# A change to a kernel

A Trainium2 kernel in raw Bass. Each change is traced through the code before it is run; then its result is given, and at the end why.

## The inputs

From the reference program:

~~~python
D_MODEL = 1024
BATCH = 1
SEQ = 1024
DEPTH = 2
HEAD_DIM = 64
N_MIXERS = 2
A_Q_HEADS = 16
A_KV_HEADS = 4
A_HALF_WINDOW = 128
B_GROUPS = ((128, 1), (512, 4), (2048, 16))
B_Q_HEADS = 8
B_KV_HEADS = 2
D_FF = -(-8 * D_MODEL // (3 * 256)) * 256
A_QKV = (A_Q_HEADS + 2 * A_KV_HEADS) * HEAD_DIM
B_QKV = len(B_GROUPS) * (B_Q_HEADS + 2 * B_KV_HEADS) * HEAD_DIM
A_OUT = A_Q_HEADS * HEAD_DIM
B_OUT = B_Q_HEADS * HEAD_DIM
N_A_LAYERS = (DEPTH + 1) // 2
N_B_LAYERS = DEPTH // 2
RMS_EPS = 1e-6
NEG = -1e30
DEPTH_2 = 1
MIX_WIDTH = D_MODEL
SSM_WIDTH = MIX_WIDTH // 2
CONV_WIDTH = MIX_WIDTH - SSM_WIDTH
SSM_GROUP = 16
SSM_N_GROUPS = SSM_WIDTH // SSM_GROUP
SSM_STATE = 64
CONV_HEAD_DIM = 64
CONV_N_HEADS = CONV_WIDTH // CONV_HEAD_DIM
CONV_K = 3
DT_MIN = 0.001
DT_MAX = 0.1
EPS = 1e-6
IN_COLS = 2 * SSM_WIDTH + 4 * CONV_WIDTH
_drawn_inputs = setup_inputs
def setup_inputs(seed=0):
    out = dict(first_inputs(seed))
    for name, value in second_inputs(seed + 1).items():
        if name != "x":
            out[name + "_2"] = value
    return out
def setup_inputs(seed=0):
    import zlib
    import numpy as np
    out = dict(_drawn_inputs(seed))
    spreads = {}
    factors = {'norm_mix': 4.277,
     'a_sink': 62.376,
     'norm_gain_2': 3.372,
     'ssm_a_re_2': 64.0,
     'ssm_a_im_2': 49.672,
     'ssm_log_dt_2': 51.712,
     'ssm_b_re_2': 64.0,
     'ssm_b_im_2': 64.0,
     'ssm_c_re_2': 64.0,
     'ssm_c_im_2': 64.0,
     'ssm_d_2': 3.426,
     'b_glu_2': 200.0,
     'final_norm_gain_2': 23.882}
    for name, (base, spread) in spreads.items():
        noise = np.random.default_rng([zlib.crc32(name.encode()), seed]).standard_normal(out[name].shape)
        drawn = base * np.exp(spread * noise) if base else spread * noise
        out[name] = jnp.asarray(drawn.astype(out[name].dtype))
    for name, factor in factors.items():
        out[name] = (out[name] * factor).astype(out[name].dtype)
    return out
~~~

## The kernel

This version passes the check below. Parts that the changes do not touch are left out, as marked.

~~~python
from contextlib import ExitStack
import concourse.bass as bass
import numpy as np
from concourse import mybir
F32 = mybir.dt.float32
F32R = mybir.dt.float32r
ALU = mybir.AluOpType
ACT = mybir.ActivationFunctionType
P = 128
D = 1024
S = 1024
KC = D // P
ST = S // P
HALF = 512
DH = 64
# ... lines 16 to 22 left out
NG, GC, NS = 32, 16, 64
NP = NG // 2
TB = 8
NB = S // TB
# ... lines 27 to 30 left out
        self.layer, self.head, self.group, self.dil = layer, head, group, dil
        self.chunks = chunks
        self.first = first
# ... lines 34 to 52 left out
    def add(self, name, d, frees=1, readies=1):
        self.used[d] += readies
        self.of[name] = (d, self.used[d], self.freed[d])
        self.freed[d] += frees
# ... lines 57 to 62 left out
        self.last, self.dmas, self.of = [None] * 3, [0] * 3, {}
    def add(self, name, s, last, dmas=1):
        self.dmas[s] += dmas
        self.of[name] = (s, self.last[s], 16 * self.dmas[s])
        self.last[s] = last
    def block(self, name, counts, lasts):
        self.of[name] = (list(self.last), list(self.dmas))
        self.last = list(lasts)
# ... lines 71 to 108 left out
def plan_accumulators():
    use = Ledger()
    def norm(n):
        use.add(("norm sum", n), 3)
        use.add(("norm spread", n), 2, frees=0)
    for k in range(KC):
# ... lines 115 to 121 stand in the diff
    use.block(("mix", 1), [0] * 4, [0] * 4)
# ... lines 123 to 129 stand in the diff
    use.add(("r spread",), 3)
    for j, w in CONVS:
        use.add(("conv", j, w), w)
        if (j, w) == (0, 3):
            use.add(("c^T",), 3)
    for e in range(2):
        use.add(("z", e), e)
    for what in ("lag", "win"):
        for d in range(4):
            use.add((what, d), 2 + d % 2)
    for e in range(2, 4):
        use.add(("z", e), e)
    for e in range(4):
        use.add(("u", e), e, frees=2)
    for n, e in enumerate(HALVES):
        use.add(("u^T", e), n)
    for h in range(2):
        use.add(("w re", h), 0)
        use.add(("w im", h), 1)
    for n in range(3):
        use.add(("out conv", n), 2 + n % 2)
    for what in ("y", "y^T"):
        for e, d in zip(HALVES, (3, 2, 0, 1)):
            use.add((what, e), d)
    use.add(("out conv", 3), 3)
    for e in range(4):
        use.add(("glu", e), (2, 0, 1, 3)[e])
    for n, m in enumerate(OUT_TURN):
        use.add(("out", m), n % 3)
    use.add(("x spread",), 3)
    use.add(("norm sum", 6), 3)
    for t in range(ST):
        use.add(("store", t), t % 4)
    return use.of
# ... lines 164 to 171 left out
LAST_SPLITS = [name for name, _ in TILES]
MIX_TILES = [[(what, u) for u in us for what in ("kv", "q0", "q1")] for us in (range(4), range(4, 10))]
SPLITS = MIX_TILES[0] + [("wo", 0, m) for m in range(KC)] + MIX_TILES[1] + [("wo", 1, n) for n in range(4)] + LAST_SPLITS
def norm_turn(n):
    return min(n, 4) - 1
# ... lines 177 to 194 left out
    for n, (name, last) in enumerate(TILES):
        s.add(name, (n + 1) % 3, last)
    return s.of
def two_blocks_kernel(nc, x, x_rows, c, ada_tiles, columns, ffn_w_in, ffn_w_out, a_tiles, a_w_out, a_sink,
                      b_tiles, b_w_out, w_in_2, ssm_a_re_2, ssm_a_im_2, ssm_log_dt_2,
                      ssm_b_re_2, ssm_b_im_2, ssm_c_re_2, ssm_c_im_2, ssm_d_2, w_glu_2, w_out_2, out):
    UNITS = units()
    ACC, WTS = plan_accumulators(), plan_weights()
    ctx = ExitStack()
    with ctx:
        def sb(name, shape, dt=F32):
            return ctx.enter_context(nc.sbuf_tensor(name, shape, dt))
        def sem(name):
            return ctx.enter_context(nc.semaphore(name))
        with ExitStack() as parts:
            def part(name, shape):
                return parts.enter_context(nc.sbuf_tensor(name, shape, F32R))
# ... lines 212 to 221 left out
        xT = sb("xT", [P, KC, S])
        wpair = [sb(f"wpair{s}", [P, 2048]) for s in range(3)]
        arena_words = 28928
        arena = sb("arena", [P, arena_words])
# ... lines 226 to 228 left out
        mod = sb("mod", [P, 2, 48])
# ... lines 230 to 240 left out
        psum = ctx.enter_context(nc.psum_tensor("psum", [P, 4096], F32))
        acc = [psum[:, 1024 * d:1024 * d + 1024] for d in range(4)]
        ADA_B, COND, GAINS, B_GLU, CONV_W = 0, 96, 104, 160, 164
# ... lines 244 to 251 left out
        for layer, (n_out, width, keys, vals) in enumerate(((8, 384, S, 8), (12, 256, S + P, 9))):
# ... lines 253 to 286 left out
        o_low = [first_eight, first_eight[0:4]]
        o_high = [[gate_place[:, k, :] for k in range(2)] + [w_high_flat[:, S * k:S * k + S] for k in (2, 0, 1, 3, 4, 5)], first_eight[4:8]]
# ... lines 289 to 351 left out
        z_re, z_im, s_cos, s_sin, a_r, a_i = (small() for _ in range(6))
        in_r, in_i, mag, mag8 = (small() for _ in range(4))
        dt, angle, den, inv, st0, st1, st2, st3 = (small() for _ in range(8))
# ... lines 355 to 358 left out
        x_landed = [sem(f"x_landed{t}") for t in range(ST)]
# ... lines 360 to 364 left out
        acc_ready = [sem(f"acc_ready{d}") for d in range(4)]
        acc_free = [sem(f"acc_free{d}") for d in range(4)]
        ada_landed = [sem(f"ada_landed{b}") for b in range(3)]
        ada_first = [sem(f"ada_first{k}") for k in range(KC)]
        ada_dots = sem("ada_dots")
        ada_read = sem("ada_read")
        dve_step = sem("dve_step")
# ... lines 372 to 377 stand in the diff
        h_ready = sem("h_ready")
        x_ready = sem("x_ready")
        o_high_ready = sem("o_high_ready")
        share_high_ready = sem("share_high_ready")
        share_split = sem("share_split")
        pick_step = sem("pick_step")
# ... lines 384 to 486 left out
        def read_by(last):
# ... lines 488 to 495 left out
            d, number = acc_number(last)
# ... lines 497 to 503 left out
        def squared(n, k):
            return last_squares[k] if n == 6 else hT[:, k, :]
# ... lines 506 to 537 left out
        def _(sp):
            def into(name):
                s, last, _ = WTS[name]
                if last:
                    done, number = read_by(last)
                    sp.wait_ge(done, number)
                return wpair[s], w_landed[s]
            def load(name, rows, k):
                w, landed = into(name)
                sp.dma_start(w[:, :].rearrange("p (k n) -> p k n", k=k), rows).then_inc(landed, 16)
            def load_tile(name, rows, k):
                w, landed = into(name)
                sp.dma_start(w[:, 0:1024].rearrange("p (k n) -> p k n", k=k), rows).then_inc(landed, 16)
# ... lines 551 to 554 left out
            def load_steps(f, following):
                lasts, _ = WTS[("ffn", f)]
# ... lines 557 to 587 left out
                done, number = read_by(lasts[1])
# ... lines 589 to 591 left out
                done, number = read_by(lasts[0])
# ... lines 593 to 624 left out
                load_tile(("wo", 0, m), wo_rows[0][:, :, P * m:P * m + P], KC)
            done, number = read_by(("q1", 3))
# ... lines 627 to 631 left out
                load_tile(("wo", 0, m), wo_rows[0][:, :, P * m:P * m + P], KC)
# ... lines 633 to 641 left out
                load_tile(("wo", 1, n), wo_rows[1][:, :, 256 * n:256 * n + 256], 4)
            done, number = read_by(("q1", 9))
# ... lines 644 to 646 left out
            load_tile(("wo", 1, 3), wo_rows[1][:, :, 768:1024], 4)
# ... lines 648 to 665 left out
            done, number = read_by(("u", 3))
# ... lines 667 to 673 left out
            d, number = acc_number(("y", 3))
# ... lines 675 to 677 left out
            d, number = acc_number(("y^T", 3))
# ... lines 679 to 686 left out
            for t in range(ST):
                d, _, freed = ACC[("store", t)]
# ... lines 689 to 692 left out
        def _(pool):
# ... lines 694 to 771 left out
            for q in range(2):
                rows, groups = slice(NS * q, NS * q + NS), slice(NP * q, NP * q + NP)
                pool.dma_start(are[rows, :], ssm_a_re_2[0, groups].rearrange("c s -> s c"), allow_slow_non_contiguous=True).then_inc(ssm_landed, 16)
                pool.dma_start(aim[rows, :], ssm_a_im_2[0, groups].rearrange("c s -> s c"), allow_slow_non_contiguous=True).then_inc(ssm_landed, 16)
                pool.dma_start(ldt[rows, :], ssm_log_dt_2[:, groups].to_broadcast([NS, NP])).then_inc(ssm_landed, 16)
            for at in (0, 32):
                pool.dma_start(d_in[at:at + GC, :], ssm_d_2[0].rearrange("g h -> h g"), allow_slow_non_contiguous=True).then_inc(ssm_landed, 16)
            for r, (b_ap, c_ap) in enumerate(((ssm_b_re_2, ssm_c_re_2), (ssm_b_im_2, ssm_c_im_2))):
                for q in range(2):
                    rows = slice(NS * q, NS * q + NS)
                    pool.dma_start(b_raw[rows, r], b_ap[0, NP * q:NP * q + NP].rearrange("c s h -> s c h")).then_inc(ssm_landed, 16)
                    for n in range(2):
                        eight = c_ap[0, NP * q + 8 * n:NP * q + 8 * n + 8]
                        pool.dma_start(c_raw[:, r, n, rows], eight.rearrange("c h s -> (c h) s")).then_inc(ssm_landed, 16)
# ... lines 786 to 859 left out
            pool.wait_ge(acc_free[3], ACC[("stats",)][2] + 1)
# ... lines 861 to 865 left out
            pool.wait_ge(acc_free[3], ACC[("c^T",)][2] + 1)
# ... lines 867 to 885 left out
        def _(pe):
            def take(name):
                d, number, freed = ACC[name]
                if freed:
                    pe.wait_ge(acc_free[d], freed)
                return acc[d], acc_ready[d]
            def weights(name):
                s, _, landed = WTS[name]
                pe.wait_ge(w_landed[s], landed)
                return wpair[s]
            def dense(dst, chunks, w, src, first=True, last=True):
                for n, k in enumerate(chunks):
                    for t in range(2):
# ... lines 899 to 911 stand in the diff
                return mm
            def spare_products(n, dst=psum[:, 3584:3840]):
                for _ in range(n):
# ... lines 915 to 923 stand in the diff
                    return
                dst, ready = take(("norm spread", n))
                spare_products(3)
                pe.wait_ge(rstd_ready, n + 1)
                for t in range(ST):
                    mm = nc.tensor.matmul(dst[:, P * t:P * t + P], rst[:, n, 4, t:t + 1].to_broadcast([P, P]), ident[:, :], start=True, stop=True)
                mm.then_inc(ready, 1)
                spare_products(8)
            def tile_of(name, k):
                pe.wait_ge(tile_split, SPLITS.index(name) + 1)
                _, high, low = tile_parts(name)
                return (v.rearrange("p (k n) -> p k n", k=k) for v in (high, low))
            def project(u, slot):
                for i in range(3 * slot, 3 * slot + 3):
                    if i == 28:
                        turn_values(u)
                    what, half, use, k = piece_of(u, i)
                    if k == 0:
                        pe.wait_ge(proj_free[half], bank_use(half, use, u))
                    project_chunk(u, what, half, k, psum[:, HALF * half:HALF * half + HALF])
            def project_chunk(u, what, half, k, dst):
                high, low = tile_of((what, u), KC)
                rows = slice(HALF * half, HALF * half + HALF)
                nc.tensor.matmul(dst, high[:, k, :], hT_high[:, k, rows], start=k == 0, stop=False)
                nc.tensor.matmul(dst, high[:, k, :], h_low_mix[:, k, rows], start=False, stop=False)
                mm = nc.tensor.matmul(dst, low[:, k, :], hT_high[:, k, rows], start=False, stop=k == KC - 1)
                if k == KC - 1:
                    mm.then_inc(proj_ready[half], 1)
            def project_first(u):
                for k in range(KC):
# ... lines 954 to 956 left out
                    pe.wait_ge(h_ready, KC * 2 * UNITS[u].layer + k + 1)
# ... lines 958 to 965 left out
            def turn_x(k):
                dst, ready = take(("xn", k))
                pe.wait_ge(scaled_ready, ST)
# ... lines 969 to 981 left out
            def scores(t, pair):
# ... lines 983 to 990 left out
                for h in (2 * pair, 2 * pair + 1):
# ... lines 992 to 997 left out
                    rows = slice(DH * (h % 2), DH * (h % 2) + DH)
                    nc.tensor.matmul(score_place(t, h)[:, lo:hi], lay["q"][rows, u % 2, h // 2, P * n:P * n + P],
                                     lay["k"][rows, u % 2, key + lo:key + hi], start=True, stop=True).then_inc(scores_ready, 1)
# ... lines 1001 to 1026 left out
            def attention(first, last):
                if first:
                    _, freed = ACC[("mix", UNITS[first].layer)]
                    for d in range(2):
                        pe.wait_ge(acc_free[d], freed[d])
# ... lines 1032 to 1051 left out
            def first_output(chunks):
                dst, ready = take(("wo", 0, 0)) if 0 in chunks else (acc[0], acc_ready[0])
                high, low = tile_of(("wo", 0, 0), KC)
                mm = split_products(dst, chunks, lambda k: high[:, k, :], lambda k: low[:, k, :], lambda k: o_high[0][k], lambda k: o_low[0][k],
                                    lambda k: pe.wait_ge(o_split, k + 1), 0 in chunks, KC - 1 in chunks)
                if KC - 1 in chunks:
                    mm.then_inc(ready, 1)
            def feed(l, f):
                _, freed = ACC[("ffn", l)]
                def by_chunk(ap):
                    return ap.rearrange("p (k n) -> p k n", k=4)
                def first_step():
                    for d in range(4):
                        if freed[d]:
                            pe.wait_ge(acc_free[d], freed[d])
# ... lines 1067 to 1084 left out
                def with_h(s, name, operand, dst, first, half):
                    rows = slice(HALF * half, HALF * half + HALF)
# ... lines 1087 to 1089 left out
                def down(s, b, ms, first=False, places=(0, 1) * 4):
                    for m in ms:
# ... lines 1092 to 1102 left out
                        for n, (w, src) in enumerate(((high, hid_high_at[b]), (low, hid_high_at[b]), (high, hid_low_at[b]))):
                            if m == 0 and n == 2:
                                pe.wait_ge(hid_parts, s + (STEPS * f + 1))
                            for t in range(2):
                                mm = nc.tensor.matmul(dst[:, HALF * t:HALF * t + HALF], w, src[:, t, :], start=n == 0, stop=n == 2)
# ... lines 1108 to 1145 left out
                step(STEPS - 1, 0, last=True)
                down(STEPS - 1, 2, range(KC), places=LAST_PLACES)
            pe.wait_ge(const_ready, 2)
            attention(0, 4)
            pe.wait_ge(const_ready, 6)
            def project_o(layer, m, chunks, tile, at):
# ... lines 1152 to 1159 stand in the diff
            norm(1)
            feed(0, 0)
            norm(2)
            attention(4, 10)
            pe.wait_ge(lse_ready, 3)
            for g, dil in enumerate((1, 4, 16)):
                dst, ready = take(("lse", g))
                for n in range(ST):
                    rows = arena[:, 12288 + 64 * g + 8 * n:12288 + 64 * g + 8 * n + 32]
                    for q in range(4):
# ... lines 1170 to 1180 left out
                        mm = nc.tensor.matmul(dst[32 * q:32 * q + 32, at:at + size], rows, cols, start=True, stop=True, tile_position=(0, 32 * q))
                mm.then_inc(ready, 1)
            spare_products(14)
            def alpha(m, g):
# ... lines 1185 to 1189 left out
                for n, q in enumerate((0, 2, 1, 3)):
                    if n > 1:
                        pe.wait_ge(pick_step, 4 * turn + n - 1)
                    part, dst = slice(32 * q, 32 * q + 32), place[:, 256 * q:256 * q + 256]
# ... lines 1194 to 1196 left out
            def early_o(n, k):
                if k == 0:
                    early[n] = take(("wo", 1, n))
                dst, ready = early[n]
                pe.wait_ge(o_split, KC + k + 1)
                high, low = tile_of(("wo", 1, n // 2), 4)
                cols = slice(P * (n % 2), P * (n % 2) + P)
# ... lines 1204 to 1224 left out
            def project_h(name, wait=None):
                dst, ready = take(name)
                high, low = tile_of(name, KC)
                split_products(dst, range(KC), lambda k: high[:, k, :], lambda k: low[:, k, :], lambda k: hT_high[:, k, :],
                               lambda k: h_low_mix[:, k, :], wait).then_inc(ready, 1)
# ... lines 1230 to 1265 left out
            def lag_pair(d, k, r):
                for q in range(2):
                    rows, cc = slice(NS * q, NS * q + NS), 4 * d + k
# ... lines 1269 to 1271 left out
            def z_with_lags(e):
                dst, ready = take(("z", e))
                high, low = tile_of(("z", e), KC)
                for k in range(KC):
                    mm = split_products(dst, [k], lambda k: high[:, k, :], lambda k: low[:, k, :], lambda k: hT_high[:, k, :],
                                        lambda k: h_low_mix[:, k, :], None, k == 0, k == KC - 1)
                    for n in (8 * e + k,) if e == 0 else (8 + 2 * k, 9 + 2 * k) if k < 4 else ():
# ... lines 1279 to 1282 left out
                        if n % 4 == 3:
                            pair.then_inc(acc_ready[2 + n // 4 % 2], 1)
# ... lines 1285 to 1297 left out
            for n in range(4):
                high, low = tile_of(("u", n), 2)
                pairs = [(k, d) for k in (2 * n, 2 * n + 1) for d in range(4)]
                for k, d in pairs if n < 3 else sorted(pairs, key=lambda kd: kd[1]):
# ... lines 1302 to 1308 left out
                    if k == KC - 1:
                        mm.then_inc(acc_ready[d], 1)
                if n < 3:
                    mm.then_inc(u_step, 1)
            for d in range(4):
                pe.wait_ge(acc_free[d], ACC[("u", d)][2] + 2)
# ... lines 1315 to 1329 left out
            for h in range(2):
                for d in (h, 2 + h):
                    pe.wait_ge(acc_free[ACC[("u^T", d)][0]], ACC[("u^T", d)][2] + 1)
# ... lines 1333 to 1342 left out
            def y_near(d):
                dst, _ = take(("y", d))
# ... lines 1345 to 1348 left out
            def y_far(ds, r):
                for k in range(8):
                    for d in ds:
                        q, cc = divmod(8 * d + k, NP)
                        rows = slice(NS * q, NS * q + NS)
                        mm = nc.tensor.matmul(acc[ACC[("y", d)][0]][:, P * k:P * k + P], s_prev[rows, r, cc, :], cpow[rows, r, cc, 1:TB + 1, :],
                                              start=False, stop=k % 4 == 3 and r == 1)
                        if k == 7 and r == 1:
                            mm.then_inc(acc_ready[ACC[("y", d)][0]], 1)
# ... lines 1358 to 1386 left out
            def out_part(m, conv):
# ... lines 1388 to 1393 left out
                mm = split_products(dst, range(4, 8) if conv else range(4), lambda k: high[:, k, :], lambda k: low[:, k, :],
# ... lines 1395 to 1397 left out
            def out_ssm(m):
                dst, ready = take(("out", m))
                high, low = tile_of(("out ssm", m // 2), 4)
                cols = slice(P * (m % 2), P * (m % 2) + P)
                split_products(dst, range(4), lambda k: high[:, k, cols], lambda k: low[:, k, cols], lambda k: y_high[4 + k],
# ... lines 1403 to 1421 left out
            for t in range(ST):
# ... lines 1423 to 1427 left out
        def _(act):
            def ready(name):
                d, number = ACC[name][:2]
                act.wait_ge(acc_ready[d], number)
                return acc[d]
            def copied(name):
                d, _, freed = ACC[name]
                act.wait_ge(acc_free[d], freed + 1)
            def copy(dst, name, src=None, scale=1.0):
                a = ready(name)
# ... lines 1438 to 1445 stand in the diff
                    tile_highs(("q0", 4))
                act.wait_ge(acc_free[3], ACC[("norm sum", n)][2] + 1)
                nc.scalar.activation(dev[:, n, :], var[:, n, :], ACT.Sqrt).then_inc(dev_ready, 1)
                if n in (1, 3):
                    first_highs(n // 2)
                l, at = n // 2, 24 * (n % 2)
                for k in range(KC):
                    act.wait_ge(scaled, KC * (n - 1) + k + 1)
                    whole = h_whole if n % 2 else h_whole_mix
                    shift = mod[:, l, at + k:at + k + 1]
                    ins = nc.scalar.activation(hT_high[:, k, :], whole[:, k, :], ACT.Identity, bias=shift)
                    if n in (1, 3):
                        if k >= 4:
                            nc.scalar.activation(token_raw["T4"][:, k - 4, :], whole[:, k, 0:HALF], ACT.Identity, bias=shift)
                        ins = nc.scalar.activation(token_raw["T3" if k < 4 else "T2"][:, k % 4, :], whole[:, k, HALF:S], ACT.Identity, bias=shift)
                    ins.then_inc(shifted, 1)
            def first_highs(f):
                d, number = acc_number(("wo", f, KC - 1))
                act.wait_ge(acc_ready[d], number)
# ... lines 1465 to 1471 left out
            def feed(f, following):
# ... lines 1473 to 1546 left out
                for t in range(2):
                    nc.scalar.activation(gate_half[:, t, :], acc[0][:, HALF * t:HALF * t + HALF], ACT.Silu).then_inc(gate_ready, 1)
# ... lines 1549 to 1561 left out
            def tile_highs(name):
                s, _, landed = WTS[name]
                whole, high, _ = tile_parts(name)
# ... lines 1565 to 1585 left out
            def turned_copy(t):
# ... lines 1587 to 1591 left out
                nc.scalar.activation(LAY[UNITS[u].layer]["pt"][:, t % 2, 0:cols], psum[:, 2048:2048 + cols], ACT.Copy).then_inc(pt_read, 1)
# ... lines 1593 to 1619 left out
            def o_highs(layer, k):
                nc.scalar.activation(o_high[layer][k], LAY[layer]["oT"][:, k, :], ACT.Copy).then_inc(o_high_ready, 1)
# ... lines 1622 to 1637 left out
            for k in range(KC):
                act.wait_ge(gg_ready, k + 1)
                a = ready(("xn", k))
                nc.scalar.activation(xT[:, k, :], a, ACT.Identity, bias=mod[:, 0, k:k + 1], scale=gain[:, 0, k:k + 1]).then_inc(
                    acc_free[ACC[("xn", k)][0]], 1)
                copied(("xn", k))
                nc.scalar.activation(hT_high[:, k, :], xT[:, k, :], ACT.Copy).then_inc(shifted, 1)
# ... lines 1645 to 1653 left out
            tile_highs(("wo", 0, 2))
            norm(1, lambda k: copied(("wo", 0, k)), lambda k: tile_highs(("wo", 0, k + 3)) if k + 3 < KC else None)
# ... lines 1656 to 1666 left out
            for m in range(4):
                act.wait_ge(mixed, m + 1)
                nc.scalar.activation(o_high[1][m], LAY[1]["oT"][:, m, :], ACT.Copy).then_inc(o_high_ready, 1)
            norm(3, lambda k: copied(("wo", 1, k)), lambda k: tile_highs(("wo", 1, 3)) if k == 2 else None)
# ... lines 1671 to 1673 left out
            for k in range(KC):
                ffn_done(1, k)
                nc.scalar.activation(hT_high[:, k, :], xT[:, k, :], ACT.Copy, scale=gain[:, 5, k:k + 1]).then_inc(gained, 1)
                nc.scalar.activation(squares_a[:, k, :], xT[:, k, :], ACT.Square).then_inc(sq_a, 1)
# ... lines 1678 to 1685 left out
            act.wait_ge(acc_free[3], ACC[("stats",)][2] + 1)
# ... lines 1687 to 1716 left out
            for d in range(4):
                nc.scalar.activation(u_blk[:, 2 * d], ready(("u", d))[:, 0:HALF].rearrange("p (g h) -> p g h", g=NG),
                                     ACT.Copy, scale=r_token[:, 2 * d:2 * d + 1]).then_inc(acc_free[d], 1)
# ... lines 1720 to 1724 left out
            def gelu(d):
                src = ready(("y", d)).rearrange("p (g j h) -> p j g h", g=8, j=TB)
                nc.scalar.activation(y_blk[:, :, P * d:P * d + P].rearrange("p j (g h) -> p j g h", g=8), src,
                                     ACT.Gelu_apprx_tanh).then_inc(acc_free[ACC[("y", d)][0]], 1)
# ... lines 1729 to 1758 left out
            for n, m in enumerate(OUT_TURN):
# ... lines 1760 to 1762 left out
                nc.scalar.activation(squared(6, n), x_last[m], ACT.Square).then_inc(squares, 1)
                if n in (1, 3, 4):
                    tile_highs({1: ("out ssm", 1), 3: ("out", 6), 4: ("out", 7)}[n])
            act.wait_ge(acc_free[3], ACC[("norm sum", 6)][2] + 1)
            nc.scalar.activation(dev[:, 6, :], var[:, 6, :], ACT.Sqrt).then_inc(dev_ready, 1)
            act.wait_ge(rstd_ready, 6)
            for t in range(0, ST, 2):
                copy(arena[:, S * t:S * t + S], ("store", t), None, rst[:, 6, 4, t:t + 1])
        @block.vector
        def _(dve):
            steps = [0]
            def after(ins):
                steps[0] += 1
                ins.then_inc(dve_step, 1)
                dve.wait_ge(dve_step, steps[0])
            def ready(name):
                d, number = ACC[name][:2]
                dve.wait_ge(acc_ready[d], number)
                return acc[d]
            def copied(name):
                d, _, freed = ACC[name]
                dve.wait_ge(acc_free[d], freed + 1)
            def free(name):
                return acc_free[ACC[name][0]]
# ... lines 1787 to 1792 left out
            def piece(m):
                l, first = (0, 16 + 2 * m) if m < 16 else (1, 2 * m - 32)
                dve.wait_ge(ada_landed[2], 16 * (m + 1))
                for b in range(2):
                    ins = modulation(ada_mid[:, b], mod[:, l, first + b:first + b + 1], vec[:, 48 * l + first + b:48 * l + first + b + 1])
                ins.then_inc(ada_read, 1)
            def second_piece(k):
                dve.wait_ge(ada_landed[k % 2], 16 * (k // 2 + 1))
                modulation(ada_ffn[k % 2], mod[:, 1, 8 + k:9 + k], vec[:, 56 + k:57 + k]).then_inc(ada_read, 1)
            def late_piece(m):
                dve.wait_ge(ada_landed[0], 16 * (m + 5))
                modulation(ada_late, mod[:, 1, 16 + m:17 + m], vec[:, 64 + m:65 + m], cond_late).then_inc(ada_read, 1)
            def sum_squares(n, k):
                if k > 0:
# ... lines 1807 to 1813 stand in the diff
                    first_lows(n // 2, FIRST_TURN[0:2])
                if n == 2:
                    tile_lows(("q0", 4))
                normalise(n)
            def deviations(n):
                sum_squares(n, KC - 1)
                a = ready(("norm sum", n))
                nc.vector.tensor_scalar(var[:, n, :], a[:, 0:ST], 1.0 / D, EPS, ALU.mult, ALU.add).then_inc(acc_free[3], 1)
# ... lines 1822 to 1832 left out
            def normalise(n):
# ... lines 1834 to 1838 left out
                if n < 4:
                    l, at = n // 2, 24 * (n % 2) + 8
                    after(nc.vector.scalar_tensor_tensor(gain[:, n, :], mod[:, l, at:at + 8], 1.0, g, ALU.add, ALU.mult))
# ... lines 1842 to 1844 left out
                def low(k):
# ... lines 1846 to 1851 left out
                    v, shift = (h_whole if n % 2 else h_whole_mix)[:, k, :], mod[:, n // 2, at:at + 1]
                    nc.vector.scalar_tensor_tensor((h_low if n % 2 else h_low_mix)[:, k, :], v, shift, as_f32(hT_high[:, k, :]), ALU.add, ALU.subtract).then_inc(h_ready, 1)
                for k in range(KC):
                    dst = h_whole if n % 2 else h_whole_mix
                    nc.vector.scalar_tensor_tensor(dst[:, k, :], xT[:, k, :], gain[:, n, k:k + 1], spread, ALU.mult, ALU.mult).then_inc(scaled, 1)
                    if n in (1, 3) and k < 4:
                        dve.wait_ge(scaled, KC * (n - 1) + k + 1)
                        nc.vector.tensor_tensor(token_raw["T1"][:, k, :], dst[:, k, HALF:S], dst[:, k, 0:HALF], ALU.subtract).then_inc(token_made, 1)
# ... lines 1860 to 1868 left out
            def feed(l, f):
# ... lines 1870 to 1899 left out
                def add_down(s, m, src=None):
                    dve.wait_ge(down_done, 8 * s + (176 * f + m + 1))
                    nc.vector.scalar_tensor_tensor(xT[:, m, :], acc[m % 2] if src is None else src, mod[:, l, 40 + m:41 + m], xT[:, m, :], ALU.mult, ALU.add).then_inc(down_added, 1)
                def add(s, name, dst, x, y, product):
                    dve.wait_ge(product_done, product_number(f, s, product))
                    nc.vector.tensor_tensor(dst, x, y, ALU.add).then_inc(product_added, 1)
# ... lines 1906 to 2034 left out
            def values(u):
# ... lines 2036 to 2040 left out
                nc.vector.tensor_copy(v[:, 0:ST, :].rearrange("p n d -> p (n d)"), psum[:, 0:HALF]).then_inc(proj_free[0], 1)
# ... lines 2042 to 2070 left out
            def normalised(t):
# ... lines 2072 to 2076 left out
                total = stat_l[:, ti, :]
                if a.layer == 0:
                    total = stat_s[:, t, 2, :]
                    after(nc.vector.tensor_tensor(total, stat_l[:, t, :], stat_s[:, t, 1, :], ALU.add))
                after(nc.vector.reciprocal(stat_i[:, ti, :], total))
                for h in range(4):
                    s = s_place(t)[:, h, lo:hi]
                    ins = nc.vector.tensor_scalar(s, s, stat_i[:, ti, h:h + 1], None, ALU.mult)
                ins.then_inc(p_ready, 1)
            def outputs(t):
# ... lines 2087 to 2090 left out
                dst, rows = lay["oT"][:, m:m + 2, :], psum[:, 3584:3840].rearrange("p (m q) -> p m q", m=2)
# ... lines 2092 to 2095 left out
                else:
                    dst = dst.rearrange("p m (a r) -> p m r a", r=16)[:, :, 2 * n:2 * n + 2, :]
                    rows = rows.rearrange("p m (r a) -> p m r a", r=2)
                nc.vector.tensor_copy(dst, rows).then_inc(o_read, 1)
# ... lines 2100 to 2134 left out
            def o_lows(layer, k):
                dve.wait_ge(o_high_ready, KC * layer + k + 1)
                nc.vector.tensor_tensor(o_low[layer][k], LAY[layer]["oT"][:, k, :], as_f32(o_high[layer][k]), ALU.subtract).then_inc(o_split, 1)
            def add_product(name, k, g):
                a = ready(name)
                ins = nc.vector.scalar_tensor_tensor(xT[:, k, :], a, g, xT[:, k, :], ALU.mult, ALU.add)
                ins.then_inc(free(name), 1)
            def gained_low(k):
                dve.wait_ge(sq_a, k + 1)
                dve.wait_ge(x_spilled[k], 16)
                nc.vector.scalar_tensor_tensor(h_low_mix[:, k, :], xT[:, k, :], gain[:, 5, k:k + 1], as_f32(hT_high[:, k, :]),
# ... lines 2146 to 2153 left out
            dve.wait_ge(x_squared, ST)
# ... lines 2155 to 2158 left out
            for t in range(4, ST):
                nc.vector.tensor_scalar(scaled_ident[:, t, :], ident[:, :], rst[:, 0, 4, t:t + 1], None, ALU.mult).then_inc(scaled_ready, 1)
            dve.wait_ge(cond_ready, 1)
            def first_low(k):
                dve.wait_ge(shifted, k + 1)
                nc.vector.tensor_tensor(h_low_mix[:, k, :], xT[:, k, :], as_f32(hT_high[:, k, :]), ALU.subtract).then_inc(h_ready, 1)
            for k in range(KC):
                dve.wait_ge(ada_first[k], 16)
                for b in range(2):
                    at = KC * b + k
                    modulation(ada_start[:, k % 6, b], mod[:, 0, at:at + 1], vec[:, at:at + 1]).then_inc(ada_dots, 1)
                dve.wait_ge(ada_dots, 2 * k + 2)
                nc.vector.scalar_tensor_tensor(gain[:, 0, k:k + 1], mod[:, 0, KC + k:KC + k + 1], 1.0, vec[:, GAINS + k:GAINS + k + 1],
# ... lines 2172 to 2178 left out
            first_low(KC - 1)
            dve.wait_ge(small_landed, 16)
            attention(0, 4)
            for k in range(3, KC):
                o_lows(0, k)
# ... lines 2184 to 2190 stand in the diff
                    tile_lows(("wo", 0, k + 3))
# ... lines 2192 to 2197 stand in the diff
            attention(4, 10)
            dve.wait_ge(log_ready, 1)
            for g in range(3):
                nc.vector.tensor_tensor(lse[:, g].rearrange("p n (j h) -> p j n h", j=2), loglen[:, 2 * g:2 * g + 2],
                                        stat_n[:, 16 * g:16 * g + 16, :].rearrange("p (j n) h -> p j n h", j=2), ALU.subtract).then_inc(lse_ready, 1)
            for g, dil in enumerate((1, 4, 16)):
# ... lines 2204 to 2224 left out
                        o_lows(1, m - 1)
                dve.wait_ge(alpha_read, 3 * m + 3)
                after(nc.vector.tensor_tensor(mix_tmp[:, 3], mix_tmp[:, 0], mix_tmp[:, 1], ALU.add))
                nc.vector.tensor_tensor(LAY[1]["oT"][:, m, :], mix_tmp[:, 3], mix_tmp[:, 2], ALU.add).then_inc(mixed, 1)
                dve.wait_ge(mixed, m + 1)
# ... lines 2230 to 2240 stand in the diff
                gained_low(k)
            tile_lows(LAST_SPLITS[2])
            for k in range(KC):
                total, weight = squares_b[:, 0, :], gain[:, 4, k:k + 1]
                if k == 0:
                    nc.vector.tensor_scalar(total, squares_a[:, 0, :], weight, None, ALU.mult).then_inc(sum_b, 1)
                else:
                    dve.wait_ge(sum_b, k)
                    nc.vector.scalar_tensor_tensor(total, squares_a[:, k, :], weight, total, ALU.mult, ALU.add).then_inc(sum_b, 1)
# ... lines 2250 to 2256 left out
            nc.vector.tensor_scalar(var[:, 4, :], sums[:, 0:ST], 1.0 / D, EPS, ALU.mult, ALU.add)
            nc.vector.tensor_scalar(mean_b[:, :], sums[:, ST:2 * ST], 1.0 / D, None, ALU.mult).then_inc(acc_free[3], 1)
            dve.wait_ge(acc_free[3], ACC[("stats",)][2] + 1)
# ... lines 2260 to 2270 left out
            nc.vector.tensor_copy(r_tile.rearrange("p (b i) -> p i b", i=TB), spread.rearrange("p (i b) -> p i b", i=TB)).then_inc(acc_free[3], 1)
# ... lines 2272 to 2274 left out
            for j in range(4):
# ... lines 2276 to 2281 left out
                else:
                    nc.vector.tensor_tensor(conv_y, ready(("conv", j, 0)), r_squared, ALU.mult).then_inc(acc_free[0], 1)
                    tile_lows(LAST_SPLITS[4 * j + 3])
                    copied(("conv", j, 0))
                nc.vector.tensor_tensor(conv_v[:, 2:2 + S], conv_y, ready(("conv", j, 1)), ALU.mult).then_inc(acc_free[1], 1)
# ... lines 2287 to 2291 left out
                nc.vector.tensor_tensor(conv_y, conv_y, ready(("conv", j, 2)), ALU.mult).then_inc(acc_free[2], 1)
                tile_lows(LAST_SPLITS[4 * j + 5])
                nc.vector.tensor_tensor(conv_v[:, 2:2 + S], ready(("conv", j, 3)), r_tile, ALU.mult).then_inc(acc_free[3], 1)
# ... lines 2295 to 2303 left out
                if j == 0:
                    c_rows = ready(("c^T",))[:, 0:512].rearrange("p (r c h) -> p r c h", r=2, c=NP)
                    nc.vector.tensor_copy(cpow[:, 0, :, 0, :], c_rows[:, 0]).then_inc(c_ready, 1)
                    nc.vector.tensor_scalar(cpow[:, 1, :, 0, :], c_rows[:, 1], -1.0, None, ALU.mult).then_inc(acc_free[3], 1)
            dve.wait_ge(conv_ready, 4)
            def z_out(e):
                nc.vector.tensor_tensor(zs[:, e, :], ready(("z", e)), r_tile, ALU.mult).then_inc(acc_free[e], 1)
            for d in range(4):
                a = ready(("lag", d))
                for q in range(2):
                    ins = nc.vector.tensor_copy(by_lag[q][:, 4 * d:4 * d + 4].rearrange("p g j h -> p (g j h)"), a[0:GC, HALF * q:HALF * q + HALF])
                ins.then_inc(free(("lag", d)), 1)
# ... lines 2316 to 2324 left out
            for q in range(2):
                for g in range(NP):
                    v, n, rows = by_lag[q][:, g, 0, :], NP * q + g, slice(32 * q, 32 * q + GC)
                    ins = nc.vector.scalar_tensor_tensor(v, ident[rows, rows], d_in[rows, n:n + 1], v, ALU.mult, ALU.add)
                ins.then_inc(lag_ready, 1)
# ... lines 2330 to 2341 left out
            for d in range(4):
                nc.vector.tensor_scalar(u_blk[:, 2 * d + 1], ready(("u", d))[:, HALF:S].rearrange("p (g h) -> p g h", g=NG),
                                        r_token[:, 2 * d + 1:2 * d + 2], None, ALU.mult).then_inc(acc_free[d], 1)
# ... lines 2345 to 2361 left out
            def states(h):
                for cc in range(8 * h, 8 * h + 8):
                    for r in range(2):
                        z = turned[:, r, cc, :]
                        ins = nc.vector.tensor_tensor_scan(z, mag8[:, cc:cc + 1].to_broadcast([P, NB]), z, 0.0, ALU.mult, ALU.add)
# ... lines 2367 to 2408 left out
            for n, m in enumerate(OUT_TURN):
                x_m = (x_early[:, m, :] if m < 4 else x_last[m]).rearrange("p (b i) -> p b i", i=TB)
                ins = nc.vector.scalar_tensor_tensor(x_m, x_m, vec[:, GAINS + 32 + m:GAINS + 33 + m], spread, ALU.mult, ALU.mult)
                if n == KC - 1:
                    ins.then_inc(acc_free[3], 1)
                    dve.wait_ge(acc_free[3], ACC[("x spread",)][2] + 1)
# ... lines 2415 to 2433 left out
def _mix_tiles(w, firsts):
    rows = w.reshape(KC, P, -1).transpose(1, 0, 2)
# ... lines 2436 to 2440 left out
def _laid_out(inputs):
# ... lines 2442 to 2445 left out
    rows = {name: a[name].reshape(-1, P) for name in vectors}
# ... lines 2447 to 2469 left out
~~~

## The check

Each version is built for the chip and then run in the instruction-level simulator with its race detector on. The run must end, and the outputs must be finite and agree with the reference within bounds. A version can fail by a data race, a semaphore race, a deadlock, NaN or inf, wrong values, a read of memory that it has not written, or a refusal by the build. The simulator fills memory that was never written with NaN and refuses most reads of bytes that still belong to an earlier tile. The race detector takes semaphore waits and drains, with what follows from them, as order. Queue order serves between TensorE's matmuls and transposes, except in the row-tile case below; on another engine it does not order a compute instruction's write after an earlier compute instruction's read, whatever the distance. It also counts as data races, when nothing orders them, two engines on one PSUM bank and 32-partition quadrant, reads included; two matmuls from different row tiles of one tiling mode into one bank and quadrant; and two Pool instructions in which different Q7 cores both read or both write the same 16 partitions, the cores being counted from each operand's start partition. A wait on an engine's compute instruction covers its earlier compute instructions. Most reads of SBUF or PSUM bytes last written under another tensor's name are refused, padding included.

## Change 1, to the kernel above

~~~diff
--- before.py
+++ after.py
@@ -115,7 +115,7 @@
         use.add(("xn", k), 2 + k % 2)
     use.block(("mix", 0), [0] * 4, [0] * 4)
     for m in range(KC):
-        use.add(("wo", 0, m), m % 3)
+        use.add(("wo", 0, m), m % 3, readies=2 if m == KC - 1 else 1)
     norm(1)
     use.block(("ffn", 0), [0] * 4, [0] * 4)
     norm(2)
@@ -123,7 +123,7 @@
     for g in range(3):
         use.add(("lse", g), g)
     for m in range(KC):
-        use.add(("wo", 1, m), m % 3)
+        use.add(("wo", 1, m), m % 3, readies=2 if m == KC - 1 else 1)
     norm(3)
     use.block(("ffn", 1), [0] * 4, [0] * 4)
     use.add(("stats",), 3)
@@ -372,6 +372,9 @@
         pool_step = sem("pool_step")
         squares = sem("squares")
         squares_summed = sem("squares_summed")
+        half_added = sem("half_added")
+        half_squared = sem("half_squared")
+        half_summed = sem("half_summed")
         dev_ready = sem("dev_ready")
         rstd_ready = sem("rstd_ready")
         scaled = sem("scaled")
@@ -899,13 +902,13 @@
                         mm = nc.tensor.matmul(dst[:, HALF * t:HALF * t + HALF], w(k), src(k)[:, HALF * t:HALF * t + HALF],
                                               start=first and n == 0, stop=last and n == len(chunks) - 1)
                 return mm
-            def split_products(dst, chunks, high, low, src_high, src_low, wait=None, first=True, last=True):
+            def split_products(dst, chunks, high, low, src_high, src_low, wait=None, first=True, last=True, halves=range(2)):
                 for n, k in enumerate(chunks):
                     if wait:
                         wait(k)
                     for w, srcs in ((high, (src_high, src_low)), (low, (src_high,))):
                         for m, src in enumerate(srcs):
-                            for t in range(2):
+                            for t in halves:
                                 mm = nc.tensor.matmul(dst[:, HALF * t:HALF * t + HALF], w(k), src(k)[:, HALF * t:HALF * t + HALF],
                                                       start=first and n == 0 and w is high and m == 0,
                                                       stop=last and n == len(chunks) - 1 and w is low)
@@ -915,9 +918,12 @@
                     nc.tensor.matmul(dst, ident[:, :], pick[:, 0:2, :], start=True, stop=True)
             def norm(n):
                 dst, ready = take(("norm sum", n))
-                spare_products(8, psum[:, 0:256] if n == 2 else psum[:, 3584:3840])
-                pe.wait_ge(squares_summed, (KC - 1) * (norm_turn(n) + 1))
+                spare_products(3 if n in (1, 3) else 8, psum[:, 0:256] if n == 2 else psum[:, 3584:3840])
                 for t in range(ST):
+                    if n in (1, 3) and t == 0:
+                        pe.wait_ge(half_summed, 1 + n // 2)
+                    if t == (ST // 2 if n in (1, 3) else 0):
+                        pe.wait_ge(squares_summed, (KC - 1) * (norm_turn(n) + 1))
                     mm = nc.tensor.matmul(dst[:, t:t + 1], squared(n, 0)[:, P * t:P * t + P], ones[:, :], start=True, stop=True)
                 mm.then_inc(ready, 1)
                 if n == 6:
@@ -1152,8 +1158,9 @@
                 dst, ready = take(("wo", layer, m))
                 high, low = tile_of(tile, chunks)
                 wait = (lambda k: pe.wait_ge(o_split, KC * layer + k + 1)) if m == 0 else None
-                split_products(dst, range(chunks), lambda k: high[:, k, at:at + P], lambda k: low[:, k, at:at + P],
-                               lambda k: o_high[layer][k], lambda k: o_low[layer][k], wait).then_inc(ready, 1)
+                for halves in ((range(2),) if m < KC - 1 else ((0,), (1,))):
+                    split_products(dst, range(chunks), lambda k: high[:, k, at:at + P], lambda k: low[:, k, at:at + P],
+                                   lambda k: o_high[layer][k], lambda k: o_low[layer][k], wait, halves=halves).then_inc(ready, 1)
             first_output(range(2, KC))
             for m in range(1, KC):
                 project_o(0, m, KC, ("wo", 0, m), 0)
@@ -1438,8 +1445,13 @@
                 nc.scalar.activation(dst, a if src is None else src(a), ACT.Copy, scale=scale).then_inc(acc_free[ACC[name][0]], 1)
             def norm(n, wait_chunk, between=None):
                 for k in range(KC):
+                    rows = slice(0, S)
+                    if n in (1, 3) and k == KC - 1:
+                        act.wait_ge(half_added, 1 + n // 2)
+                        nc.scalar.activation(squared(n, k)[:, 0:HALF], xT[:, k, 0:HALF], ACT.Square).then_inc(half_squared, 1)
+                        rows = slice(HALF, S)
                     wait_chunk(k)
-                    nc.scalar.activation(squared(n, k), xT[:, k, :], ACT.Square).then_inc(squares, 1)
+                    nc.scalar.activation(squared(n, k)[:, rows], xT[:, k, rows], ACT.Square).then_inc(squares, 1)
                     if between:
                         between(k)
                 if n == 2:
@@ -1807,7 +1819,25 @@
                     dve.wait_ge(squares, KC * norm_turn(n) + k + 1)
                     if (KC - 1) * norm_turn(n) + k > 1:
                         dve.wait_ge(squares_summed, (KC - 1) * norm_turn(n) + k - 1)
-                    nc.vector.tensor_tensor(squared(n, 0), squared(n, 0), squared(n, k), ALU.add).then_inc(squares_summed, 1)
+                    rows = slice(HALF, S) if n in (1, 3) and k == KC - 1 else slice(0, S)
+                    total = squared(n, 0)[:, rows]
+                    nc.vector.tensor_tensor(total, total, squared(n, k)[:, rows], ALU.add).then_inc(squares_summed, 1)
+            def last_product(l, g):
+                k, n = KC - 1, 1 + 2 * l
+                d, number, _ = ACC[("wo", l, k)]
+                for h in range(2):
+                    rows = slice(HALF * h, HALF * h + HALF)
+                    dve.wait_ge(acc_ready[d], number - 1 + h)
+                    ins = nc.vector.scalar_tensor_tensor(xT[:, k, rows], acc[d][:, rows], g, xT[:, k, rows], ALU.mult, ALU.add)
+                    if h == 1:
+                        ins.then_inc(acc_free[d], 1)
+                    else:
+                        ins.then_inc(half_added, 1)
+                        sum_squares(n, k - 1)
+                        dve.wait_ge(half_squared, 1 + l)
+                        dve.wait_ge(squares_summed, (KC - 1) * norm_turn(n) + k - 1)
+                        total = squared(n, 0)[:, rows]
+                        nc.vector.tensor_tensor(total, total, squared(n, k)[:, rows], ALU.add).then_inc(half_summed, 1)
             def norm(n):
                 deviations(n)
                 if n in (1, 3):
@@ -2184,7 +2214,7 @@
             tile_lows(("wo", 0, 2))
             dve.wait_ge(x_back, 16)
             dve.wait_ge(ada_read, 20)
-            for k in range(KC):
+            for k in range(KC - 1):
                 add_product(("wo", 0, k), k, mod[:, 0, 16 + k:17 + k])
                 sum_squares(1, k - 1)
                 if k + 3 < KC:
@@ -2192,6 +2222,7 @@
                 if k < KC - 1:
                     for n in ([k] if k < 6 else [6, 7]):
                         second_piece(n)
+            last_product(0, mod[:, 0, 16 + KC - 1:16 + KC])
             norm(1)
             feed(0, 0)
             norm(2)
@@ -2230,11 +2261,12 @@
             o_lows(1, 3)
             dve.wait_ge(x_back, 32)
             dve.wait_ge(ada_read, 60)
-            for k in range(KC):
+            for k in range(KC - 1):
                 add_product(("wo", 1, k), k, mod[:, 1, 16 + k:17 + k])
                 sum_squares(3, k - 1)
                 if k == 2:
                     tile_lows(("wo", 1, 3))
+            last_product(1, mod[:, 1, 16 + KC - 1:16 + KC])
             norm(3)
             feed(1, 1)
             for k in range(3, KC):
~~~

### Trace

1. Hunks in order.
- Plan, both layers: `("wo", l, 7)` on accumulator 7 % 3 = 1 now counts two readies and still one free.
- Three semaphores: `half_added`, `half_squared`, `half_summed`.
- `split_products` gains `halves`, which picks the 512-column bank.
- TensorE `norm`: 3 spare products for n in (1, 3), and the sum matmuls wait in two stages.
- `project_o`: m = 7 runs half 0, then half 1, with one increment each.
- ACT `norm`: the square of chunk 7 is split into columns 0:512 and 512:1024.
- DVE: `sum_squares` covers only the upper half at k = 7, and `last_product` is new.
- DVE loops stop at k = 6, then call `last_product`, in both layers.

2. Ledger. `self.used[d] += readies` comes before the number is stored, so `number` for wo 7 is the value after both increments. With U the previous count on accumulator 1, the number is U + 2. TensorE raises U + 1 after half 0 and U + 2 after half 1. `dve.wait_ge(acc_ready[d], number - 1 + h)` asks for U + 1 and then U + 2. `first_highs` waits for `acc_number(("wo", f, KC - 1))`; if that number is the ledger's, it is U + 2 and both passes over the weights are done. Later users of accumulator 1 take their numbers from the same ledger, so they shift by one together.

3. Does every wo 7 really raise two? `project_o` picks `((0,), (1,))` when m is 7, and `.then_inc(ready, 1)` sits inside the loop. Layer 0 calls it for m in 1..7. Layer 1's calling loop is left out. `early_o` holds open accumulators in `early[n]`, at m % 3, so without a free only three can be open, m = 0..2. Tile 7 through `project_o` fits that, though the line is not printed.

4. PSUM of wo 7. acc[1] is columns 1024:2048; half 0 is 1024:1536 (bank 2) and half 1 is 1536:2048 (bank 3). In each pass `start` is true only for the first chunk's high-by-high product, and `stop` falls on the low-weight product of the last chunk. Every group is therefore opened in its own bank. The Trainium skill's PSUM page has `first_mm` clear only the 2 KiB bank it targets, so opening half 1 leaves bank 2's bits and data alone. For m < 7, `(range(2),)` makes one pass over both halves, as before.

5. Can DVE collide with TensorE? During h = 0 DVE reads `acc[d][:, rows]` with rows 0:512, bank 2 only, while TensorE writes bank 3. For h = 1 it waits for U + 2 before reading bank 3. TensorE's next work there is spare products in 3584:3840 (bank 7) and norm sums in bank 6. ACT reads `xT` from SBUF in this stretch. No two engines share a bank here.

6. DVE counts, n = 1, turn 0. The loop k = 0..6 calls sums for k - 1, so squares 1..5 are summed when it ends: `squares_summed` = 5. A middle trip, k = 3, calls `sum_squares(1, 2)`, waiting for squares 3 and summed 1, unchanged. In `last_product`, h = 0 adds into xT[:, 7, 0:512] and raises `half_added` to 1. `sum_squares(1, 6)` waits for squares 7 and summed 5, and gives summed 6. Next come `half_squared` 1 and summed ≥ 0 + 7 - 1 = 6, so the read of `total` follows the full-width add. `half_summed` becomes 1. At h = 1 the upper xT half is added and `acc_free[1]` rises once.
`deviations(1)` then calls `sum_squares(1, 7)`: squares 8, summed 6, columns 512:1024, giving summed 7. All eight squares enter both halves exactly once.

7. n = 3, turn 2. `sum_squares(3, 6)` waits for squares 16 + 7 = 23 and summed 14 + 5 = 19, leaving 20. The half add waits for 14 + 6 = 20. The final add waits for squares 24 and leaves 21. The half semaphores reach 2, matching `1 + l` and `1 + n // 2`. `squares` still gets 8 increments per norm, since the lower square increments another semaphore.

8. ACT. At k = 7 it waits for `half_added` before squaring columns 0:512, then `wait_chunk(7)` waits for acc_free[1], raised only by the h = 1 instruction, before it squares 512:1024. While ACT reads xT's lower half, DVE writes no part of xT: its h = 1 add into the upper half follows the wait for `half_squared`. Does the earlier write to hT[:, 7, 0:512] overtake a reader? Squares of chunks 0..6 are already written while wo 7 runs, and all wo products of a tile read all source chunks. TensorE is still in wo 7 at this write, however. The placement of `hT` is left out, so an alias of chunk 7 alone cannot be excluded from print; no printed line reads it then.

9. Could this cycle? TensorE half 0 needs tile 7 split, which ACT starts at `between(4)` in layer 0, before k = 7. In layer 1 the last tile is handled at k = 2. DVE h = 0 needs TensorE half 0; ACT needs DVE h = 0; DVE's half sum needs ACT's lower square and square 6, which ACT issued earlier. TensorE half 1 needs none of these. The chain runs one way.

10. TensorE norm sums. t = 0..3 read squared(n, 0) columns 0:512 after `half_summed`; t = 4 waits for `squares_summed` 7 or 21, then reads 512:1024. The later DVE add touches only 512:1024, so the overlap is disjoint. For n = 2 and 6 the wait falls at t = 0 with 14 and 28, as before. The ready increment sits after t = 7. Does the earlier write to bank 6 meet an old reader? `take` waits for accumulator 3's frees, and the wo products already waited for `o_split`, which follows the attention outputs. Shortening spare products removes filler only.

11. DVE neighbours. The later scaling of xT reads chunk 7 after the norm chain: squares 8 follows ACT's wait on acc_free, which follows h = 1. The dropped k = 7 loop trip had no tile or modulation piece: `k + 3 < KC` and `k < KC - 1` were false, and layer 1 acts only at k == 2. The scalar is mod column 16 + 7 = 23, the same one. The two SBUF inputs start at partition 0, with one PSUM input per product, which is legal. The three semaphores come out of the 256 on the core, of which some are reserved, and the full total is not printed.

12. Weighing. No fault was found in counts, banks, halves or coverage. The riskiest new access is TensorE reading the lower half of squared(n, 0) while DVE still adds the upper; `pe.wait_ge(half_summed, 1 + n // 2)` with the `squares_summed` wait at t = 4 closes it. The residual doubts are the unseen hT placement and layer 1's caller. The forecast is that this version should pass.

Verdict before the run: it passes the check (chance of passing: 90 in 100).

### Result

The version passed the check. It also gave the right result on a Trainium2 chip.

## Why change 1 passed

A near version failed with a data race:

~~~text
RaceCondition: Single-core race (core 0)
WRITE(arena) without proper synchronization with prior op READ(arena) which is PE instruction #11577, but this WRITE is only synchronized with PE instructions through #11573.
Prior Instruction I-10717 :  PE Matmult out=[dt.float32@psum_set+3072:[[4096, 128], [1, 1]]] in=[dt.float32@ones_set:[[1, 128], [1, 1]], dt.float32@arena_set+16630:[[28928, 128], [1, 128]]] start_tensor_calc=True stop_tensor_calc=True tile_size=(128, 128) tile_position=(0, 0) 
[cut]
~~~

From that version to this one:

~~~diff
--- before.py
+++ after.py
@@ -919,9 +919,9 @@
             def norm(n):
                 dst, ready = take(("norm sum", n))
-                spare_products(8 if n == 2 else 3, psum[:, 0:256] if n == 2 else psum[:, 3584:3840])
+                spare_products(3 if n in (1, 3) else 8, psum[:, 0:256] if n == 2 else psum[:, 3584:3840])
                 for t in range(ST):
                     if n in (1, 3) and t == 0:
                         pe.wait_ge(half_summed, 1 + n // 2)
-                    if t == (0 if n == 2 else ST // 2):
+                    if t == (ST // 2 if n in (1, 3) else 0):
                         pe.wait_ge(squares_summed, (KC - 1) * (norm_turn(n) + 1))
                     mm = nc.tensor.matmul(dst[:, t:t + 1], squared(n, 0)[:, P * t:P * t + P], ones[:, :], start=True, stop=True)
~~~

The tightest place is TensorE's early reading of the summed squares. For n = 1 and 3, `pe.wait_ge(half_summed, 1 + n // 2)` precedes t = 0..3, which read columns 0:512. The add still outstanding covers only `slice(HALF, S)`, and `squares_summed` 7 or 21 precedes t = 4.

Norms 2 and 6 have no half sum. `if t == (ST // 2 if n in (1, 3) else 0)` keeps their waits, 14 and 28, before t = 0. In the near version, `0 if n == 2 else ST // 2` moved the n = 6 wait to t = 4, with no `half_summed` wait in its place. Its first four sum matmuls could then read squares while they were being written.

The message fits: PE #11577 writes psum column 3072, where accumulator 3 starts, and reads 128 arena columns against `ones`. Order reached only #11573; the three spare products likely fill the gap. The message is cut before the writer is named; likely it is a square or a running add of norm 6.

The deciding rule comes from the check's text and the message: accesses by two engines to the same bytes, at least one of them a write, need order from semaphore waits or drains, or from what follows from them. The code shows which norms have that order.

The trace in hindsight. The forecast was right. Step 10 decided it: it separates the disjoint halves and keeps n = 2 and 6 at t = 0 with 14 and 28. Step 2's "shift by one together" holds only until the second layer's wo 7; later users of accumulator 1 shift by two in all, still consistently through the ledger. The other counts hold on recount, including summed 5, 6, 7 and 19, 20, 21. Step 3 rested on layer 1's left-out calling loop and step 8 on the unseen placement of `hT`. The pass settles both doubts for the simulator, since missing readies or an unordered overlap would have been reported. The right result on the chip is a separate observation.

To carry over. When a shared helper's wait is moved later for some calls because a new half-way semaphore covers the early reads, evaluate the new condition for every call value, and check that each call without that semaphore still waits before its first read.
